# A change to a kernel

A Trainium2 kernel in Tile. Each change is traced through the code before it is run; then its result is given, and at the end why.

## The inputs

From the reference program:

~~~python
D_MODEL = 1024
BATCH = 1
SEQ = 1024
DEPTH = 1
DEC_BATCH = 1
DEC_SEQ = 64
PAST_LEN = 1024
CHUNK = 64
Q_BLOCK = 128
HEAD_DIM = 64
N_HEADS_A = 8
N_KV_A = 2
N_IDX_HEADS = 8
IDX_DIM = 64
TOPK_MAX = 256
N_HEADS_B = 8
MIX_WIDTH = (N_HEADS_A + N_HEADS_B) * HEAD_DIM
ROT_DIM = HEAD_DIM // 4
ROPE_THETA = 500000.0
D_FF = 2816
LN_EPS = 1e-5
ALPHA = (2.0 * DEPTH) ** 0.25
BETA = (8.0 * DEPTH) ** -0.25
COL_SIZES = (N_HEADS_A * HEAD_DIM, N_KV_A * HEAD_DIM, N_KV_A * HEAD_DIM,
             N_IDX_HEADS * IDX_DIM, IDX_DIM, N_IDX_HEADS,
             N_HEADS_B * HEAD_DIM, N_HEADS_B * HEAD_DIM, N_HEADS_B * HEAD_DIM, N_HEADS_B)
N_IN = sum(COL_SIZES)
kernel_name = "hybrid_dsa_fox_streaming_step"
_drawn_inputs = setup_inputs
def setup_inputs(seed: int = 0) -> dict:
    key = jax.random.key(seed)
    ks = jax.random.split(key, 24)
    f32 = jnp.float32
    nrm = lambda k, shape, scale: jax.random.normal(k, shape, f32) * scale
    cache_rows = (DEPTH, DEC_BATCH, PAST_LEN)
    return {
        "x_prompt": nrm(ks[0], (BATCH, SEQ, D_MODEL), 1.0),
        "x_sample": nrm(ks[1], (DEC_BATCH, DEC_SEQ, D_MODEL), 1.0),
        "cache_k_a": nrm(ks[2], cache_rows + (N_KV_A, HEAD_DIM), 1.0),
        "cache_v_a": nrm(ks[3], cache_rows + (N_KV_A, HEAD_DIM), 1.0),
        "cache_kidx_a": nrm(ks[4], cache_rows + (IDX_DIM,), 1.0),
        "cache_k_b": nrm(ks[5], cache_rows + (N_HEADS_B, HEAD_DIM), 1.0),
        "cache_v_b": nrm(ks[6], cache_rows + (N_HEADS_B, HEAD_DIM), 1.0),
        "cache_logf_b": jax.nn.log_sigmoid(jax.random.uniform(ks[7], cache_rows + (N_HEADS_B,), f32, 1.0, 5.0)
                                           + nrm(ks[8], cache_rows + (N_HEADS_B,), 1.0)),
        "w_in": nrm(ks[9], (DEPTH, D_MODEL, N_IN), D_MODEL ** -0.5),
        "b_f": jax.random.uniform(ks[10], (DEPTH, N_HEADS_B), f32, 1.0, 5.0),
        "w_out": nrm(ks[11], (DEPTH, MIX_WIDTH, D_MODEL), BETA * MIX_WIDTH ** -0.5),
        "ln1_g": 1.0 + nrm(ks[12], (DEPTH, D_MODEL), 0.05),
        "ln1_b": nrm(ks[13], (DEPTH, D_MODEL), 0.02),
        "ffn1_w_gate": nrm(ks[14], (DEPTH, D_MODEL, D_FF), D_MODEL ** -0.5),
        "ffn1_w_up": nrm(ks[15], (DEPTH, D_MODEL, D_FF), D_MODEL ** -0.5),
        "ffn1_w_down": nrm(ks[16], (DEPTH, D_FF, D_MODEL), BETA * D_FF ** -0.5),
        "ln2_g": 1.0 + nrm(ks[17], (DEPTH, D_MODEL), 0.05),
        "ln2_b": nrm(ks[18], (DEPTH, D_MODEL), 0.02),
        "ln3_g": 1.0 + nrm(ks[19], (DEPTH, D_MODEL), 0.05),
        "ln3_b": nrm(ks[20], (DEPTH, D_MODEL), 0.02),
        "ffn2_w_gate": nrm(ks[21], (DEPTH, D_MODEL, D_FF), D_MODEL ** -0.5),
        "ffn2_w_up": nrm(ks[22], (DEPTH, D_MODEL, D_FF), D_MODEL ** -0.5),
        "ffn2_w_down": nrm(ks[23], (DEPTH, D_FF, D_MODEL), BETA * D_FF ** -0.5),
    }
def setup_inputs(seed=0):
    import zlib
    import numpy as np
    out = dict(_drawn_inputs(seed))
    spreads = {}
    factors = {'cache_logf_b': 4.972, 'ln2_b': 2.862, 'ln3_b': 2.951}
    for name, (base, spread) in spreads.items():
        noise = np.random.default_rng([zlib.crc32(name.encode()), seed]).standard_normal(out[name].shape)
        drawn = base * np.exp(spread * noise) if base else spread * noise
        out[name] = __import__('jax').numpy.asarray(drawn.astype(out[name].dtype))
    for name, factor in factors.items():
        out[name] = (out[name] * factor).astype(out[name].dtype)
    return out
~~~

## The kernel

This version passes the check below. Parts that the changes do not touch are left out, as marked.

~~~python
import math
from contextlib import ExitStack
import numpy as np
import concourse.bass as bass
import concourse.tile as tile
from concourse import mybir
from concourse._compat import with_exitstack
F32 = mybir.dt.float32
F32R = mybir.dt.float32r
F16 = mybir.dt.float16
I32 = mybir.dt.int32
BF16 = mybir.dt.bfloat16
# ... lines 13 to 19 left out
SEQ = 1024
DEC = 64
PAST = 1024
FF = 2816
NF = FF // P
NT = 9
GN = (384, 384, 320)
HD = 64
# ... lines 28 to 39 left out
def hybrid_step(ctx: ExitStack, tc: tile.TileContext, i, o):
    nc = tc.nc
    V, S, G, PE, DMA = nc.vector, nc.scalar, nc.gpsimd, nc.tensor, nc.sync
# ... lines 43 to 57 left out
    mp = ctx.enter_context(tc.tile_pool(name="mp", bufs=2, side="right"))
    sp = ctx.enter_context(tc.tile_pool(name="sp", bufs=4, side="right"))
    wp = ctx.enter_context(tc.tile_pool(name="wp", bufs=3, side="right"))
    ps = ctx.enter_context(tc.tile_pool(name="ps", bufs=2, space=bass.MemoryType.PSUM))
    dp = ctx.enter_context(tc.tile_pool(name="dp", bufs=1, space=bass.MemoryType.DRAM))
# ... lines 63 to 84 left out
    def split(hi, lo, src):
        S.copy(hi, src)
        V.tensor_tensor(lo, src, f(hi), ALU.subtract)
# ... lines 88 to 95 left out
    def turned(t, z, hf):
        r = rows_of(t)
        pt = (big if wide_[0] else sm)(f"xt{t}_{hf}")
# ... lines 99 to 113 left out
    class Strassen:
# ... lines 115 to 130 left out
        def put(self, t, z, hf, zt=None):
# ... lines 132 to 135 left out
            elif hf == 0:
                self.more()
                self.set("B22", t, turned(t, z, 1))
                G.tensor_tensor(zt[:, 0:512], z[:, 0:512], zt[:, 0:512], ALU.subtract)
                self.set("T1", t, turned(t, zt, 0))
            else:
                G.tensor_tensor(z[:, 0:512], z[:, 512:1024], z[:, 0:512], ALU.subtract)
                G.tensor_tensor(z[:, 512:1024], z[:, 512:1024], zt[:, 0:512], ALU.subtract)
                G.tensor_tensor(zt[:, 512:1024], zt[:, 512:1024], z[:, 512:1024], ALU.subtract)
# ... lines 145 to 150 left out
    def wsplit(src, shape=None, room=None):
        st = wp.tile([P, 1024], F32, tag="st", name="wst")
        DMA.dma_start(st if shape is None else st.rearrange("p (a b) -> p a b", a=shape), src)
        if room is None:
# ... lines 155 to 161 left out
    TT = SEQ + DEC
    def ffn_a(xo, wg, wu, hd, wd, during, pre=()):
# ... lines 164 to 182 left out
        def emit_h(j, keep):
            a11, a22, a12, a21 = keep
            s1, s2, s4 = (xo.tmp() for _ in range(3))
            G.tensor_tensor(s1, a21, a22, ALU.add)
            G.tensor_tensor(s2, s1, a11, ALU.subtract)
            G.tensor_tensor(a21, a11, a21, ALU.subtract)
            G.tensor_tensor(s4, a12, s2, ALU.subtract)
            for nm, c in (("A11", a11), ("A12", a12), ("A22", a22), ("S1", s1), ("S2", s2), ("S3", a21), ("S4", s4)):
                DMA.dma_start(hd[nm][j // 2][j % 2], c)
        def emit_w(j):
# ... lines 193 to 198 left out
            G.tensor_tensor(b11, b12, b11, ALU.subtract)
            G.tensor_tensor(b12, b22, b12, ALU.subtract)
            G.tensor_tensor(b22, b22, b11, ALU.subtract)
            G.tensor_tensor(b21, b21, b22, ALU.subtract)
# ... lines 203 to 206 left out
        def times(g, src):
            V.scalar_tensor_tensor(g, g, 0.5, src, ALU.mult, ALU.mult)
        def body0(pss):
            Rs, Xs, old = [], [], []
            for u in range(2):
                raw = raws.pop((0, u)) if (0, u) in raws else raw_of(wg, wu, 0, u)
                R = []
                for q in range(2):
# ... lines 215 to 219 left out
                    R.append([q4(h_), q4(l_)])
                Rs.append(R)
            step = -(-len(todo) // 7)
            for u in range(2):
# ... lines 224 to 234 left out
                Xs.append(XY)
                old.append(ps_)
# ... lines 237 to 240 left out
            keep = [[None] * 2 for _ in range(2)]
# ... lines 242 to 263 left out
        def body(j, u, keep, pss):
            raw = raw_of(wg, wu, j, u)
            R = []
            for q in range(2):
                h_, l_ = (wp.tile([P, 1024], F32R, tag=tg, name=tg) for tg in ("wh", "wl"))
                split(h_, l_, raw[q].rearrange("p k c -> p (k c)"))
                R.append([q4(h_), q4(l_)])
# ... lines 271 to 273 left out
            for n, (x, y, op) in enumerate(((a21, a22, ALU.add), (None, a11, ALU.subtract),
                                            (a11, a21, ALU.subtract), (a12, None, ALU.subtract))):
                t = q4(mp.tile([P, 512], F32, tag="ssum", name=f"S{n + 1}", bufs=4))
                G.tensor_tensor(t, ss[0] if x is None else x, ss[1] if y is None else y, op)
                ss.append(t)
                hi, lo = (q4(v[:, n, :]) for v in (xo.sh, xo.sl))
                S.copy(hi, t)
                V.tensor_tensor(lo, t, f(hi), ALU.subtract)
            A = parts_of(R)
            S1, S2, S3, S4 = ([q4(v[:, n, :]) for v in (xo.sh, xo.sl)] for n in range(4))
            xy = big(f"fa{j}_{u}")
            X, Y2 = xy[:, 0:512], xy[:, 512:1024]
            Y, Z = sm(f"fy{j}_{u}"), sm(f"fz{j}_{u}")
# ... lines 287 to 339 left out
        for j in range(NJ):
# ... lines 341 to 347 left out
            late.append(sample(j, pss))
# ... lines 349 to 351 left out
    def raw_of(wg, wu, j, u):
        w = (wg, wu)[u]
        out = []
        for q in range(2):
# ... lines 356 to 361 left out
            out.append(st)
# ... lines 363 to 365 left out
    def pump(n=1):
        for _ in range(min(n, len(todo))):
            next(todo.pop(0), None)
    def pump_all():
        pump(len(todo))
    def gemm_b(nk, get, w, pre, post, rate=1, tail=2, room=None, last=False):
        for g in range(3):
# ... lines 373 to 375 left out
            for j in range(3):
                if j < 2:
                    b = big(f"gb{g}_{j}")
                    acc.append((b[:, 0:512], b[:, 512:1024]))
                else:
                    acc.append((sm(f"gb{g}_a"), sm(f"gb{g}_b")))
# ... lines 382 to 387 left out
            def step(k, j):
                (wh, wl), ls = ops[k]
                hi, lo = ls[j]
                seq = [(hi, wh), (hi, wl)] + ([(lo, wh)] if lo is not None else [])
                for n, (lt, wt) in enumerate(seq):
# ... lines 393 to 406 left out
            for j in order:
                for k in range(nk - skew, nk):
                    step(k, j)
                gens.append(post(3 * g + j, acc[j]))
                next(gens[-1])
                if last and g == 2:
                    for _ in gens[-1]:
                        pass
            for j in (0, 0, 0, 1, 1, 1, 0, 0, 2, 2, 2, 1, 1, 2, 2):
                if not last or g < 2:
                    todo.append(gens[j])
# ... lines 418 to 435 left out
    def layer_norm(t, z, acc, gt, bt):
        r = rows_of(t)
        for hf in range(2):
            cs = slice(hf * 512, (hf + 1) * 512)
            V.scalar_tensor_tensor(z[:r, cs], z[:r, cs], ALPHA, acc[hf][:r, :], ALU.mult, ALU.add)
# ... lines 441 to 451 left out
    def ln_tail(t, z, gt, bt, st=None):
        r = rows_of(t)
        done = st is not None
# ... lines 455 to 465 left out
        V.scalar_tensor_tensor(ve[:r, 1:2], rs[:r], ve[:r, 0:1], rs[:r], ALU.mult, ALU.mult)
        V.tensor_scalar(ve[:r, 1:2], ve[:r, 1:2], -0.5, 1.5, ALU.mult, ALU.add)
        V.tensor_tensor(rs[:r], rs[:r], ve[:r, 1:2], ALU.mult)
        yield
        V.scalar_tensor_tensor(z[:r], z[:r], mv[:r, 0:1], gt[:r], ALU.subtract, ALU.mult)
        yield
        V.scalar_tensor_tensor(z[:r], z[:r], rs[:r], bt[:r], ALU.mult, ALU.add)
# ... lines 473 to 478 left out
    h1d = [dp.tile([P, D], F32, name=f"h1d{t}") for t in range(NT)]
    h2d = [dp.tile([P, D], F32, name=f"h2d{t}") for t in range(NT)]
# ... lines 481 to 509 left out
    PAIRS = [(k, min(2, NJ - k)) for k in range(0, NJ, 2)]
    OPS = {"P1": ("A11", "B11"), "P2": ("A12", "B21"), "P3": ("S4", "B22"), "P6": ("S2", "T2"),
           "P5": ("S1", "T1"), "P7": ("S3", "T3"), "P4": ("A22", "T4")}
    def ffn_b(hd, wd, gn, bn, res, emit, last=False):
        wide_[0] = True
        with tc.tile_pool(name="hb", bufs=1, side="left", reuse_waits="tile") as hb_:
# ... lines 516 to 568 left out
            def begin(t, d, acc):
                V.scalar_tensor_tensor(z_of(t, d), z_of(t, d), ALPHA, acc, ALU.mult, ALU.add)
# ... lines 571 to 579 left out
            def evict(p, t, acc):
                if p == "P1":
                    u.append(mp.tile([P, 512], F32, tag="ssum", name=f"u{t}", bufs=4))
# ... lines 583 to 591 left out
                elif p == "P5":
                    add(t, 1, acc)
                    begin(t + 4, 1, acc)
                    todo.extend([finish(t)] * 6)
                elif p == "P7":
# ... lines 597 to 599 left out
                    todo.append(stats_of(t + 4))
                else:
                    add(t + 4, 0, acc)
                    g = finish(t + 4)
                    if last:
                        for _ in g:
                            pass
                    else:
                        todo.extend([g] * 6)
# ... lines 609 to 613 left out
            for p in OPS:
                late = 3 if p == "P4" else 2
                acc = [sm(f"fb{p}_{t}") for t in range(4)]
                if p == "P2":
                    load_s(1)
                for q in range(len(PAIRS)):
# ... lines 620 to 626 left out
                    if p == "P1":
                        rides.append((1, pair(w_src("B12", q), q, ("st", "wh", "wh"), wp)))
                    for d, w in rides:
                        for k in range(PAIRS[q][1]):
                            ks = PAIRS[q][0] + k
                            for h in range(2):
                                mm(samp[:, d * 512:(d + 1) * 512], hold["hs"][:, ks, :], w[h][:, k, :],
                                   p == "P1" and ks + h == 0, p != "P1" and ks + h == NJ)
# ... lines 635 to 641 left out
                if p == "P3":
# ... lines 643 to 646 left out
                    todo.extend([tail8()] * 7)
# ... lines 648 to 650 left out
    for n in range(2):
        hd_ = {nm: [dp.tile([2, P, 512], F32, name=f"hd{n}{nm}_{q}") for q in range(len(PAIRS))]
               for nm in ("A11", "A12", "A22", "S1", "S2", "S3", "S4", "T1", "T2", "T3", "T4")}
        hd_["s"] = dp.tile([2, P, NJ, DEC], F32, name=f"hd{n}s")
        hds.append(hd_)
    hd1, hd2 = hds
    def load_x(xo, wg, wu):
# ... lines 658 to 660 left out
        for n, t in enumerate((0, 1, 2, 3, 8, 4, 5, 6, 7)):
# ... lines 662 to 671 left out
        todo.extend(put(t, hf) for hf in range(2) for t in range(4, 8))
        return pre
    qiT = [dp.tile([4, 2, P, P], F32, name=f"qiT{t}") if t >= 2 else None for t in range(NT)]
    qaT = dp.tile([4, 2, P, TT], F32, name="qaT")
    qbT = dp.tile([4, 2, P, TT], F32, name="qbT")
    kaT = dp.tile([1, 2, P, TT], F32, name="kaT")
    kbT = dp.tile([4, 2, P, TT], F32, name="kbT")
    kacT = dp.tile([1, 2, P, PAST], F32, name="kacT")
    kbcT = dp.tile([4, 2, P, PAST], F32, name="kbcT")
    vaS = dp.tile([TT, 2, 2, HD], F32, name="vaS")
    vbS = dp.tile([TT, 8, 2, HD], F32, name="vbS")
    vacS = dp.tile([PAST, 2, 2, HD], F32, name="vacS")
    vbcS = dp.tile([PAST, 8, 2, HD], F32, name="vbcS")
# ... lines 685 to 689 left out
    movs = dp.tile([8, 2, TT], F32, name="movs")
    stats = dp.tile([8, 2, DEC], F32, name="stats")
    last_c = cst.tile([32, 1], F32, name="last_c")
    def cached_block(a):
        rs_ = slice(a * P, (a + 1) * P)
        kv = wp.tile([P, 1024], F32, tag="st", name="ckv")
        DMA.dma_start(kv[:, 0:512].rearrange("p (h d) -> p h d", h=8), ck_b[rs_])
        DMA.dma_start(kv[:, 512:1024].rearrange("p (h d) -> p h d", h=8), cv_b[rs_])
        pt = sm(f"ckb{a}")
        for q in range(4):
            PE.transpose(pt[:, q * P:(q + 1) * P], kv[:, q * P:(q + 1) * P], ident)
        hl = wp.tile([P, 1024], F32R, tag="wh", name="chl")
        split(hl[:, 0:512], hl[:, 512:1024], pt)
        for s in range(2):
            DMA.dma_start(kbcT[:, s, :, rs_].rearrange("a p t -> p a t"),
# ... lines 705 to 707 left out
        cv = kv[:, 512:1024].rearrange("p (h d) -> p h d", h=8)
        split(vt[:, :, 0, :], vt[:, :, 1, :], cv)
        DMA.dma_start(vbcS[rs_], f(vt))
        yield
        kv = wp.tile([P, 1024], F32, tag="st", name="cka")
        DMA.dma_start(kv[:, 0:128].rearrange("p (h d) -> p h d", h=2), ck_a[rs_])
        DMA.dma_start(kv[:, 128:256].rearrange("p (h d) -> p h d", h=2), cv_a[rs_])
        pt = sm(f"cka{a}")
        PE.transpose(pt[:, 0:P], kv[:, 0:P], ident)
# ... lines 717 to 721 left out
        split(vt[:, :, 0, :], vt[:, :, 1, :], kv[:, 128:256].rearrange("p (h d) -> p h d", h=2))
# ... lines 723 to 758 left out
        return oview(name_s, extra)
    ap_ = tc.tile_pool(name="att", bufs=1, side="left", reuse_waits="tile")
    att = ap_.__enter__()
    s0, s1 = (zp.tile([P, 8 * GN[0]], F32, tag=f"z{q}", name=f"s{q}") for q in range(2))
    kid = zp.tile([P, 2, TT], F32R, tag="z2", name="kid")
    kih, kil = kid[:, 0], kid[:, 1]
    sc = {}
    for tl, bb in ((s0, (6, 7, 8)), (s1, (2, 3, 4, 5))):
        off = 0
        for b in bb:
            n = P * (b + 1) if b < 8 else TT
            sc[b] = tl[:, off:off + n]
            off += n
    junk = s1[:, off:off + TT // 2].bitcast(F16)
    csum = att.tile([P, TT], F16, name="csum")
    chm = att.tile([P, 256], F32, name="chm")
    DMA.dma_start(chm, i["c_chunk"])
    caus = mp.tile([P, 512], F32, tag="hsh", name="caus")[:, 0:P]
    DMA.dma_start(caus, i["c_causal"])
    identr = att.tile([P, P], F32R, name="identr")
    V.tensor_copy(identr, ident)
    causr = att.tile([P, P], F32R, name="causr")
    V.tensor_copy(causr, caus)
    caussr = att.tile([P, DEC], F32R, name="caussr")
    pin_ = tc.tile_pool(name="pin", bufs=1, side="left", reuse_waits="tile")
    pin = pin_.__enter__()
    rope = pin.tile([P, NT, 2, 8], F32, name="rope")
    DMA.dma_start(rope, i["c_rope"])
    causs = pin.tile([P, DEC], F32, name="causs")
    DMA.dma_start(causs, i["c_causal_s"])
    fl = pin.tile([P, NT, 32], F32, name="fl")
    G.memset(fl, 0.0)
# ... lines 791 to 797 stand in the diff
            pw_[0].__exit__(None, None, None)
        pw_[0] = tc.tile_pool(name="piw", bufs=1, side="right", reuse_waits="tile") if n else None
        pw_[1] = pw_[0].__enter__() if n else None
        pw_[2] = n
    weights_pool(328)
    def rope_apply(t, ot, c0, nh):
        r = rows_of(t)
        v = ot[:r, c0:c0 + nh * HD].rearrange("p (h d) -> p h d", h=nh)
        x1, x2 = v[:, :, 0:8], v[:, :, 8:16]
# ... lines 807 to 818 stand in the diff
    TKR = 0.46
    tks = [None, 0.0]
    hp_ = [None]
    nbuf = [2, 2]
    def flush(left=0):
        while len(pend_h) > 2 * left:
            pend_h.pop(0)()
    def load_w(c0, n, store, eng):
        def sp2(hi, lo, src):
            S.copy(hi, src)
            eng.tensor_tensor(lo, src, f(hi), ALU.subtract)
        if store == "w":
            us = []
            for u in range(2):
                st = wp.tile([P, 1024], F32, tag="st", name="wst")
                DMA.dma_start(st.rearrange("p (a b) -> p a b", a=4),
                              w_in[u * 512:(u + 1) * 512, c0:c0 + n].rearrange("(k p) c -> p k c", p=P))
                wh = wp.tile([P, 1024], F32R, tag="wh", name="wh")
                wl = wp.tile([P, 1024], F32R, tag="wl", name="wl")
                sp2(wh, wl, st)
                us.append((wh, wl))
            def wt(k):
                h, l = us[k // 4]
                s = slice((k % 4) * 256, (k % 4) * 256 + n)
                return h[:, s], l[:, s]
        else:
            iwl = pw_[1].tile([P, KD, pw_[2]], F32R, tag="iwl", name="iwl")
            iwh = pw_[1].tile([P, KD, pw_[2]], F32R, tag="iwh", name="iwh")
            for k0, kn in ((0, 2), (2, 2), (4, 2), (6, 2)) if hp_[0] is None else ((0, 3), (3, 3), (6, 2)):
                if hp_[0] is None:
                    st = mp.tile([P, 512], F32, tag="ssum", name="ist", bufs=4)
                else:
# ... lines 851 to 857 left out
    def in_weights(gi):
        if gi < len(groups) and len(groups[gi]) == 6:
            c0, n, store = groups[gi][:3]
            groups[gi].append(load_w(c0, n, store, groups[gi][5]))
    def ot_tile(name):
        if hp_[0] is None:
            return mp.tile([P, 512], F32, tag="ssum", name=name, bufs=4) if name == "o2" else \
                mp.tile([P, 384], F32, tag="hsl", name=name)
        return pin.tile([P, 328], F32, tag="ot", name=name, bufs=5)
    def proj_tile(gi, t, mid=None):
        c0, n, store, handle, hook = groups[gi][:5]
        wt = groups[gi][6]
        r = rows_of(t)
        pt = sm(f"ip{c0}_{t}")
        s0_ = 256 if t < 2 and gi == 1 else 0
        for k in range(KD):
# ... lines 874 to 876 left out
            mm(pt[:, s0_:n], hi, b, False, lo is None and k == KD - 1)
            if lo is not None:
                mm(pt[:, s0_:n], lo, a, False, k == KD - 1)
            if mid is not None and k in (1, 4, 6):
# ... lines 881 to 888 left out
        return [lambda: handle(t, r, ot), (lambda: hook(t)) if hook is not None else (lambda: None)]
    def in_proj(gi, tiles=range(NT), ahead=2, mid=None):
        in_weights(gi)
        for t in tiles:
            h = proj_tile(gi, t, mid)
            if t == ahead:
                in_weights(gi + 1)
            flush(LAG)
            if tks[0] is not None:
                tks[1] += TKR
                while tks[1] >= 1.0:
                    tks[1] -= 1.0
                    next(tks[0], None)
            pend_h.extend(h)
    def tsplit(r, src, npair, scale, dst, c, cs, eng, name):
        pt = (big if hp_[0] is pc else sm)("ts" + name)
# ... lines 905 to 907 left out
        if hp_[0] is None:
# ... lines 909 to 914 left out
        if eng is V:
            V.scalar_tensor_tensor(lo, pv, scale, f(hi), ALU.mult, ALU.subtract)
        else:
# ... lines 918 to 920 left out
            G.tensor_tensor(lo, fv, f(hi), ALU.subtract)
# ... lines 922 to 924 left out
    def vsplit(r, src, nh, dst):
        if hp_[0] is None:
            vt = mp.tile([P, 512], F32R, tag="ssum", name="vt", bufs=4).rearrange("p (h s d) -> p h s d", h=4, s=2)
        else:
            vt = hp_[0].tile([P, 4, 2, HD], F32R, tag="vt", name="vt", bufs=nbuf[1])
        sv = src.rearrange("p (h d) -> p h d", h=nh)
        S.copy(vt[:r, :nh, 0, :], sv)
        G.tensor_tensor(vt[:r, :nh, 1, :], sv, f(vt[:r, :nh, 0, :]), ALU.subtract)
        DMA.dma_start(dst, f(vt[:r, :nh]))
# ... lines 934 to 944 left out
    wi_all = pidx.tile([P, NT, 8], F32, name="wi_all")
    def kdup(hi, lo, src):
        for c in (0, 64):
            S.copy(hi[c:c + 64], src)
            V.tensor_tensor(lo[c:c + 64], src, f(hi[c:c + 64]), ALU.subtract)
    def cached_kidx():
        kcd = pidx.tile([P, 8, HD], F32, tag="qs", name="kcd", bufs=2)
# ... lines 952 to 958 left out
    def idx_scores(t):
# ... lines 960 to 971 left out
        for d0, nn, kh_, kl_, ks in pieces:
            dst = sc[t][:, d0:d0 + nn]
            for h in range(8):
                pq = pq_tile(f"iq{t}_{h}", nn) if nn > 64 else sm(f"iq{t}_{h}_{d0}")
                for c, w in chunks(nn):
                    mm(pq[:, c:c + w], qs[:, h, :], kh_[:, ks + c:ks + c + w], True, False)
                    mm(pq[:, c:c + w], qs[:, h, :], kl_[:, ks + c:ks + c + w], False, True)
                rt = wp.tile([P, 1024], F32, tag="st", name="rt")
                S.activation(rt[:, :nn], pq[:, :nn], AF.Relu)
                if h == 0:
                    V.tensor_scalar(dst, rt[:, :nn], wi_all[:, t, 0:1], None, ALU.mult)
                else:
                    V.scalar_tensor_tensor(dst, rt[:, :nn], wi_all[:, t, h:h + 1], dst, ALU.mult, ALU.add)
# ... lines 985 to 987 left out
    def idx_all():
        for t in range(2, NT):
# ... lines 990 to 992 left out
    def idx_step():
        owed[0] += IDXR / 3.0
        while owed[0] > 0:
            n = next(idx, None)
            if n is None:
                break
            owed[0] -= n
    def h_ki(t, r, ot):
# ... lines 1001 to 1007 left out
        ks = slice(t * P, t * P + r)
        kdup(kih[:, ks], kil[:, ks], pk[:64, :r])
        for c in ((0,) if t < 8 else (0, 64)):
            V.tensor_scalar(wi_all[c:c + r, t, :], ot[:r, 320:328], IDXW, 0.125, ALU.mult, ALU.mult)
# ... lines 1012 to 1021 left out
    def quantile(p):
        a, b = -6.0, 6.0
        for _ in range(60):
# ... lines 1025 to 1033 left out
    def tk_constants():
        for e, (b, n) in enumerate(entries):
# ... lines 1036 to 1049 left out
    def topk():
# ... lines 1051 to 1067 left out
        for e, (b, n) in enumerate(entries):
# ... lines 1069 to 1075 left out
        V.tensor_scalar(sd.bitcast(I32), mv.bitcast(I32)[:, :, 1], 0.5, float(0x1FBD1DF5), ALU.mult, ALU.add)
        for s_ in range(2):
            V.scalar_tensor_tensor(B[:, 2 * s_, ne], sd, (2 * s_ - 1) * KSD, mu, ALU.mult, ALU.add)
            V.tensor_copy(B[:, 2 * s_ + 1, ne], tk_ends[:, s_, ne])
        V.tensor_tensor(T[:, ne], sd, tk_z[:, ne], ALU.mult)
        V.tensor_tensor(T[:, ne], T[:, ne], mu, ALU.add)
        yield
        for k in range(PASSES):
# ... lines 1084 to 1087 left out
            if k < PASSES - 1:
                V.tensor_tensor(nw[:, 1, ne], cnt[:, ne], tk_tg[:, ne], ALU.subtract)
# ... lines 1090 to 1093 left out
                V.tensor_tensor(pr, B[:, 2:4], B[:, 0:2], ALU.subtract)
                V.reciprocal(pr[:, 1, ne], pr[:, 1, ne])
                V.scalar_tensor_tensor(pr[:, 1, ne], B[:, 1, ne], -1.0, pr[:, 1, ne], ALU.mult, ALU.mult)
                V.tensor_tensor(pr[:, 0, ne], pr[:, 0, ne], pr[:, 1, ne], ALU.mult)
# ... lines 1098 to 1104 left out
        def mask_of(m):
# ... lines 1106 to 1108 left out
            G.tensor_scalar(zs[e], sc[b][:, :n], T[:, e:e + 1], -BIG, ALU.is_lt, ALU.mult)
# ... lines 1110 to 1112 left out
        for m, e in enumerate(order):
            b, n = entries[e]
            z = zs[e]
            V.scalar_tensor_tensor(z, sc[b][:, :n], -1.0, z, ALU.mult, ALU.add)
# ... lines 1117 to 1125 left out
        V.tensor_tensor(cnt[:, ne], tk_rk[:, ne], cnt[:, ne], ALU.subtract)
        V.tensor_tensor(q1, tk_iota.rearrange("p (one w) -> p one w", one=1).to_broadcast([P, NE, W1]),
                        wide(cnt[:, ne]), ALU.is_equal)
        V.tensor_tensor(q2, q1, U, ALU.mult)
        V.tensor_reduce(out=thr[:, ne], in_=q2, axis=AX.X, op=ALU.add)
        V.tensor_tensor(q2, U, U[:, :, WIN:W1].to_broadcast([P, NE, W1]), ALU.is_gt)
        V.tensor_tensor(q2, q2, q1, ALU.mult)
        V.tensor_reduce(out=quo[:, ne], in_=q2, axis=AX.X, op=ALU.add)
        V.memset(f(bad), 0.0)
        V.tensor_scalar(bad[:, ne], quo[:, ne], -1.0, 1.0, ALU.mult, ALU.add)
# ... lines 1136 to 1140 left out
        V.tensor_reduce(out=quo[:, ne], in_=q1, axis=AX.X, op=ALU.add)
        V.tensor_tensor(quo[:, ne], quo[:, ne], cnt[:, ne], ALU.subtract)
        V.tensor_scalar(thr[:, ne], thr[:, ne], -1.0, None, ALU.mult)
        V.tensor_reduce(out=flag[:, 0:1], in_=pb[:, 0:8], axis=AX.X, op=ALU.max)
        yield
        rv = nc.values_load(flag[0:1, 0:1], engines=[mybir.EngineType.DVE], min_val=0, max_val=P)
        with tc.If(rv > 0):
# ... lines 1148 to 1152 left out
            V.tensor_scalar(sgn, cnt, float(TOPK), -1.0, ALU.is_lt, ALU.mult)
# ... lines 1154 to 1163 left out
            V.tensor_tensor(thr[:, ne], thr[:, ne], quo[:, ne], ALU.mult)
            count(ALU.is_gt, range(NE), thr)
            V.tensor_scalar(quo, cnt, -1.0, float(TOPK), ALU.mult, ALU.add)
        yield
        for e, (b, n) in enumerate(entries):
# ... lines 1169 to 1172 left out
            V.scalar_tensor_tensor(junk[:, :n], csum[:, :n], quo[:, e:e + 1], junk[:, :n], ALU.is_le, ALU.mult)
            V.scalar_tensor_tensor(s, s, th, junk[:, :n], ALU.is_gt, ALU.add)
            yield
            G.tensor_scalar(s, s, -NEG, NEG, ALU.mult, ALU.add)
    def put(name, t, zc, ap):
        DMA.dma_start(out_rows(name + "_p", name + "_s", True, t)[:, zc:zc + ap.shape[1]], ap)
    def rows(d, t, h0, nh):
        return d[t * P:t * P + rows_of(t), h0:h0 + nh]
    def h_kb(half):
        def h(t, r, ot):
            put("new_k_b", t, half * 256, ot[:r, 0:256])
            tsplit(r, ot, 2, 1.0, kbT, 0, (half * 256, t * P), G, "kb")
# ... lines 1185 to 1189 left out
    def h_vb(half):
        def h(t, r, ot):
            put("new_v_b", t, half * 256, ot[:r, 0:256])
            vsplit(r, ot[:r, 0:256], 4, rows(vbS, t, 4 * half, 4))
# ... lines 1194 to 1196 left out
    def h_qa(half):
        def h(t, r, ot):
            rope_apply(t, ot, 0, 4)
            tsplit(r, ot, 2, 0.125, qaT, 0, (half * 256, t * P), V, "qa")
# ... lines 1201 to 1207 left out
    def log_sigmoid_cum():
        mul, add = ALU.mult, ALU.add
        a = plf.tile([P, NT, 8], F32, tag="ls_a", name="ls_a", bufs=1)
        e = plf.tile([P, NT, 8], F32, tag="ls_e", name="ls_e", bufs=1)
        q = plf.tile([P, NT, 8], F32, tag="ls_q", name="ls_q", bufs=1)
# ... lines 1213 to 1228 left out
        for t in range(NT):
# ... lines 1230 to 1257 left out
        def parts(hi, lo, nhi, nlo, src):
            V.tensor_copy(hi, src)
            V.tensor_tensor(lo, src, f(hi), ALU.subtract)
            V.tensor_scalar(nhi, f(hi), -1.0, None, ALU.mult)
            V.tensor_scalar(nlo, f(lo), -1.0, None, ALU.mult)
        V.tensor_scalar(rel[:64, 0:P], c2, c2[:, 0:1], None, ALU.subtract)
# ... lines 1264 to 1270 left out
        V.tensor_scalar(e3, rr[:64].rearrange("p (b t) -> p b t", b=nb)[:, :, 0:1].to_broadcast([64, nb, P]),
                        c2[:, 0:1], None, ALU.subtract)
# ... lines 1273 to 1284 left out
        V.tensor_scalar(sn_[:8, 0:DEC], sn_[:8, 0:DEC], last[:8, 0:1], None, ALU.subtract)
        V.tensor_scalar(sc_[:8], sc_[:8], last[:8, 0:1], -1.0, ALU.subtract, ALU.mult)
# ... lines 1287 to 1290 left out
        for s, c in ((0, ch), (1, cl)):
            DMA.dma_start(movs[:, s, 0:PAST], f(c[:8]))
            DMA.dma_start(movs[:, s, PAST:TT], f(snr[:, 2 + s]))
# ... lines 1294 to 1300 left out
        [C_QB, 256, "p", h_qb(0), None, G],
        [C_KB + 256, 256, "w", h_kb(1), lambda t: next(lsg, None), V],
        [C_QB + 256, 256, "p", h_qb(1), lambda t: next(lsg, None), V],
        [C_QA, 256, "w", h_qa(0), None, V],
        [C_QA + 256, 256, "p", h_qa(1), None, V],
        [C_KA, 256, "p", h_kva, None, V],
    ]
    tk_constants()
    in_proj(0, (2, 3, 8))
    cached_kidx()
    in_proj(1, (0, 1, 2, 3, 8), -1)
    pump_all()
    in_proj(0, (4, 5, 6, 7), -1)
    in_proj(1, (4, 5, 6, 7), 6)
    for gi in range(2, 4):
        in_proj(gi, mid=idx_step)
    flush()
    for _ in idx:
        pass
    weights_pool(256)
    pidx_.__exit__(None, None, None)
    s2 = zp.tile([P, 2 * TT], F32, tag="z2", name="s2")
    pc_ = tc.tile_pool(name="pc", bufs=2, side="left", reuse_waits="tile")
    pc = pc_.__enter__()
    plf = pc
    hp_[0] = pc
    nbuf[0] = 4
    nbuf[1] = 2
    lsg = log_sigmoid_cum()
    next(lsg)
    tk = topk()
# ... lines 1332 to 1337 stand in the diff
    pend_9 = [proj_tile(9, 0)]
    hp_[0] = hp9
    flush()
    for _ in lsg:
        pass
    pc_.__exit__(None, None, None)
    pin_.__exit__(None, None, None)
    hp_[0] = None
    pz_ = tc.tile_pool(name="pz", bufs=2, side="left", reuse_waits="tile")
# ... lines 1347 to 1353 stand in the diff
    def trow(tT, s, row):
        return tT[row // P, s, row % P:row % P + HD, :]
    def ktiles(c):
        pool, n = home(c)
        return [pool.tile([P, TT], F32R, tag=t, name=t, bufs=n) for t in ("kk", "k2")]
    def qtile(tag):
        return pz.tile([P, SEQ], F32R, tag=tag, name=tag)
    def k_rows(dst, tT, s, row, cT):
        if cT is None:
            DMA.dma_start(f(dst[:, 0:SEQ]), trow(tT, s, row)[:, 0:SEQ])
        else:
            DMA.dma_start(f(dst[:, 0:PAST]), trow(cT, s, row))
            DMA.dma_start(f(dst[:, PAST:TT]), trow(tT, s, row)[:, SEQ:TT])
    def make_k_dup(tT, row, c):
        kh, kl = ktiles(c)
        for s, k in ((0, kh), (1, kl)):
            for c in (0, 64):
                k_rows(k[c:c + 64], tT, s, row, None)
        return kh, kl
    def make_k_hl(tT, row, cT, c, bias=None):
        kk, k2 = ktiles(c)
        for s in range(2):
            k_rows(kk[64 * s:64 * s + 64], tT, s, row, cT)
        k_rows(k2[0:64], tT, 0, row, cT)
        if bias is not None:
            m, nr = bias
            DMA.dma_start(f(k2[64:66, 0:m.shape[1]]), m)
            DMA.dma_start(f(k2[66:66 + nr, 0:m.shape[1]]), cmv[0:nr, 0:m.shape[1]])
        return kk, k2
    def make_q(tT, row, tag):
        qs = qtile(tag)
# ... lines 1385 to 1387 left out
    def make_q_b(h):
        qq, q2 = qtile("qq"), qtile("q2")
        for c in (0, 64):
            DMA.dma_start(f(qq[c:c + 64]), trow(qbT, 0, h * HD)[:, 0:SEQ])
        DMA.dma_start(f(q2[0:64]), trow(qbT, 1, h * HD)[:, 0:SEQ])
# ... lines 1393 to 1395 left out
    def make_v(vS, h, vc, c):
        pool, n = home(c)
        vs = pool.tile([P, 8, 2, HD], F32R, tag="vs", name="vs", bufs=n)
        DMA.dma_start(f(vs), (vS[0:SEQ] if vc is None else vc)[:, h].rearrange("(a p) s d -> p a s d", p=P))
        if vc is None:
            return vs, None
        vn = px.tile([DEC, 2, HD], F32R, tag="vsn", name="vsn", bufs=3)
        DMA.dma_start(f(vn), vS[SEQ:TT, h])
        return vs, vn
# ... lines 1405 to 1408 left out
    def normalise(su, *parts):
        last_dve[:] = [V.reciprocal(su, su).ins]
        for e in parts:
            G.tensor_scalar(e, e, su, 1.0, ALU.mult, ALU.mult)
# ... lines 1413 to 1416 left out
    def attn_soft(ht, qp, ops):
        es = []
        su2 = sp.tile([P, 2], F32, tag="su", name="su")
        for b in (2 * qp, 2 * qp + 1):
            n = P * (b + 1)
            pq = pq_tile(f"pq{ht}_{b}", n)
            bs = slice(b * P, (b + 1) * P)
            for c, w in chunks(n):
                if ops["fox"]:
                    diag = c + w == n
                    mm(pq[:, c:c + w], ops["qq"][:, bs], ops["kk"][:, c:c + w], True, False)
                    mm(pq[:, c:c + w], ops["q2"][:84, bs], ops["k2"][:84, c:c + w], False, not diag)
                    if diag:
                        mm(pq[:, n - P:n], identr, causr, False, True)
                else:
                    mm(pq[:, c:c + w], ops["qs"][:, bs], ops["kh"][:, c:c + w], True, False)
                    mm(pq[:, c:c + w], ops["qs"][:, bs], ops["kl"][:, c:c + w], False, True)
            e = e_tile()
            mx = sp.tile([P, 1], F32, tag="mx", name="mx")
            su = su2[:, b % 2:b % 2 + 1]
            if ops["fox"]:
                V.tensor_reduce(out=mx, in_=pq[:, :n], axis=AX.X, op=ALU.max, negate=True)
                last_act[:] = [S.activation(e[:, :n], pq[:, :n], AF.Exp, bias=mx, scale=1.0, accum_out=su).ins]
            else:
                bi = sc[b] if b >= 2 else chm[:, 256 - n:256]
                V.tensor_tensor_reduce(e[:, :n], pq[:, :n], bi, -1.0, BIG, ALU.add, ALU.min, mx)
                last_act[:] = [S.activation(e[:, :n], e[:, :n], AF.Exp, bias=mx, scale=-1.0, accum_out=su).ins]
            es.append(e)
        last_dve[:] = [V.reciprocal(su2, su2).ins]
        for q in range(2):
            n = P * (2 * qp + q + 1)
            G.tensor_scalar(es[q][:, :n], es[q][:, :n], su2[:, q:q + 1], 1.0, ALU.mult, ALU.mult)
        return es
    PVLAG = 2
    pvq = []
    def pv_push(fn):
        pvq.append(fn)
        while len(pvq) > PVLAG:
# ... lines 1455 to 1461 stand in the diff
    def fetch_out():
        for q in range(3):
            for c in range(2):
                tm = mp.tile([P, 512], F32, tag="ssum", name="kept", bufs=4)
                DMA.dma_start(tm, attd[q][:, c * 512:(c + 1) * 512])
                yield
                for g in range(2):
                    put_out(xh[2 * c + g][:, 4 + q, :], xl[2 * c + g][:, 4 + q, :], tm[:, g * 256:g * 256 + 256])
                    yield
    def attn_pv(ht, qp, ops, es):
        vs = ops["vs"]
        kx, pb = ht // 2, 64 * (ht % 2)
        b0, b1 = 2 * qp, 2 * qp + 1
        box = {}
        def pv(k2, last, pp):
            if k2 == 0:
                box["acc"] = sm(f"acc{ht}_{qp}")
            acc = box["acc"]
            for hl in range(2):
                mm(acc[:, 0:256], vst(vs, k2), pp[:, hl * 512:hl * 512 + 256], k2 == 0 and hl == 0, False)
            for hl in range(2):
                if last:
                    mm(acc[:, 128:256], vst(vs, k2 + 1), pp[:, hl * 512 + 256:hl * 512 + 384], False, hl == 1)
                else:
                    mm(acc[:, 0:256], vst(vs, k2 + 1), pp[:, hl * 512 + 256:hl * 512 + 512], False, False)
            if not last:
                return
            tm = mp.tile([P, 512], F32, tag="hsh", name="tm")
            pr = slice(pb, pb + 64)
            S.copy(tm[pr, 0:256], acc[64:128, 0:256])
            V.tensor_tensor(tm[pr, 0:256], acc[0:64, 0:256], tm[pr, 0:256], ALU.add)
# ... lines 1493 to 1499 stand in the diff
            pt = sm(f"pt{ht}_{qp}_{k2}")
            lst = [(es[0], k2), (es[1], k2)] + ([] if last else [(es[0], k2 + 1)]) + [(es[1], k2 + 1)]
            for m, (e, kt) in enumerate(lst):
                PE.transpose(pt[:, m * P:(m + 1) * P], e[:, kt * P:(kt + 1) * P], ident)
            w = len(lst) * P
            pp = wp.tile([P, 1024], F32R, tag="wl", name="pp")
            split(pp[:, :w], pp[:, 512:512 + w], pt[:, :w])
            pv_push(lambda k2=k2, last=last, pp=pp: pv(k2, last, pp))
    def make_q_s(tT, row, fox):
        qa = px.tile([P, 2, P], F32R, tag="qsa", name="qsa", bufs=1)
        qb = px.tile([P, 2, P], F32R, tag="qsb", name="qsb", bufs=1)
        if fox is not None:
            G.memset(f(qa), 0.0)
            G.memset(f(qb), 0.0)
        for h in range(2):
            u = 0 if fox is None else h
            cs = slice(h * DEC, (h + 1) * DEC)
            for c in (0, 64):
                DMA.dma_start(f(qa[c:c + 64, u, cs]), trow(tT, 0, row + h * HD)[:, SEQ:TT])
            DMA.dma_start(f(qb[0:64, u, cs]), trow(tT, 1, row + h * HD)[:, SEQ:TT])
            if fox is not None:
                DMA.dma_start(f(qb[64:66, u, cs]), cmv[0:2, 0:DEC])
                DMA.dma_start(f(qb[66:68, u, cs]), stats[2 * fox + h])
        return qa, qb
    def sample_soft(kx, kvs, qab, fox):
        qa, qb = qab
        pq = big(f"sq{kx}")
        pn = sm(f"sn{kx}")
        kr = 64 if fox is None else 68
        for dst, c, s, w in ((pq, 0, 0, 512), (pq, 512, 512, 512), (pn, 0, 1024, 64)):
            seq = []
            for h in ((0,) if fox is None else (0, 1)):
                kk, k2, _ = kvs[h]
                seq += [(qa[:, h, :], kk[:, s:s + w]), (qb[:kr, h, :], k2[:kr, s:s + w])]
            if fox is not None and s == 1024:
                seq.append((identr, caussr))
            for m, (lt, rt) in enumerate(seq):
# ... lines 1537 to 1542 left out
        if fox is not None:
# ... lines 1544 to 1559 left out
    def sample_pv(kx, kvs, ex):
        e, en = ex
        shared = kvs[0] is kvs[1]
        pps = []
        for k4 in range(0, NT, 4):
            kts = range(k4, min(NT, k4 + 4))
            r = rows_of(kts[0])
            w = len(kts) * P
            pt = sm(f"spt{kx}_{k4}")
            for m, kt in enumerate(kts):
# ... lines 1570 to 1572 left out
            pps.append(pp)
            if k4 < 8:
                pv_push(lambda: None)
        def pv():
            av = sm(f"sacc{kx}")[:, 0:256].rearrange("p (s n) -> p s n", s=2)
            for h in ((0,) if shared else (0, 1)):
                n0, n1 = (0, 128) if shared else (64 * h, 64 * h + 64)
                for kt in range(NT):
                    r, m = rows_of(kt), kt % 4
                    pp = pps[kt // 4].rearrange("p (s x) -> p s x", s=2)
                    mm(av[:, :, n0:n1], vst(kvs[h][2], kt), pp[:r, :, m * P + n0:m * P + n1], kt == 0, kt == NT - 1)
            tm = mp.tile([P, 512], F32, tag="hsh", name="stm")
            tv = tm[:, 0:128].rearrange("p (s n) -> p s n", s=2)
            for h in range(2):
                pr, hs = slice(64 * h, 64 * h + 64), slice(64 * h, 64 * h + 64)
                S.copy(tv[pr], av[64:128, :, hs])
                V.tensor_tensor(tv[pr], av[0:64, :, hs], tv[pr], ALU.add)
            G.tensor_tensor(tm[:, 0:64], tm[:, 0:64], tm[:, 64:128], ALU.add)
            split(xs[0][:, kx, 0:DEC], xs[0][:, kx, DEC:P], tm[:, 0:64])
        pv_push(pv)
    def prep_b(h, c):
        def prep(ops):
            ops["kk"], ops["k2"] = make_k_hl(kbT, h * HD, None, c, (movd[h], 18))
            ops["qq"], ops["q2"] = make_q_b(h)
            ops["vs"] = make_v(vbS, h, None, c)
            ops["fox"] = True
        return prep
    kva = {}
    def prep_a(h, c):
        def prep(ops):
            kv = h // 4
            ops["fox"] = False
            if h % 4 == 0:
                kva[kv] = make_k_dup(kaT, kv * HD, c)
            ops["qs"] = make_q(qaT, h * HD, ("qq", "q2")[h % 2])
            if h % 4 == 0:
                kva[kv] += (make_v(vaS, kv, None, c),)
            ops["kh"], ops["kl"], ops["vs"] = kva[kv]
# ... lines 1611 to 1627 stand in the diff
        return (lambda: attn_soft(ht, qp, ops), lambda es: attn_pv(ht, qp, ops, es))
    def u_sample(kx, ops):
# ... lines 1630 to 1653 stand in the diff
        jn, un = flat[fi]
        soft, pv = jobs[jn][2][un]
        pend.append((pv, soft()))
    def proj_ahead(gi, t):
        while len(pend_9) > 1:
# ... lines 1659 to 1674 stand in the diff
                weights_pool(0)
                px_ = tc.tile_pool(name="px", bufs=1, side="right", reuse_waits="tile")
                px = px_.__enter__()
            jobs[prepped][0](jobs[prepped][1])
            prepped += 1
        if jn == A_JOB and un == 0:
            for _ in tk:
                pass
        soft_of(fi)
        steps += PER
        while steps >= 1.0:
            steps -= 1.0
            with tc.issue_after(last_dve[0]), tc.issue_after(last_act[0]):
                next(tk, None)
        if len(pend) > AHEAD:
            p, es = pend.pop(0)
            p(es)
        credit += SHARE
        while credit >= 1.0 and ahead_q:
            credit -= 1.0
            nx = ahead_q.pop(0)
            if nx is None:
                in_weights(10)
            else:
                pv_push(lambda nx=nx: proj_ahead(*nx))
        if jn > A_JOB:
            next(kept, None)
    for p, es in pend:
        p(es)
    while pvq:
        pvq.pop(0)()
    for _ in kept:
# ... lines 1707 to 1727 left out
    xo2.append(Strassen(xe))
# ... lines 1729 to 1748 left out
def _constants():
    f32 = np.float32
    inv = (f32(500000.0) ** (-np.arange(8, dtype=f32) * f32(2.0) / f32(16.0))).astype(f32)
    pos = np.zeros((NT, P), f32)
    pos.reshape(-1)[:SEQ + DEC] = np.arange(SEQ + DEC, dtype=f32)
    ang = (pos[:, :, None] * inv[None, None, :]).astype(f32).astype(np.float64)
    rope = np.stack([np.cos(ang), np.sin(ang)], axis=2).astype(f32)
# ... lines 1756 to 1764 left out
    return {
        "c_ident": np.eye(P, dtype=f32),
        "c_rope": np.ascontiguousarray(rope.transpose(1, 0, 2, 3)),
# ... lines 1768 to 1772 left out
def kernel(**inputs):
# ... lines 1774 to 1787 left out
    return tuple(r.results[0][name] for name, _ in _OUTS)
~~~

## The check

Each version is built for the chip and then run in the instruction-level simulator with its race detector on. The run must end, and the outputs must be finite and agree with the reference within bounds. A version can fail by a data race, a semaphore race, a deadlock, NaN or inf, wrong values, a read of memory that it has not written, or a refusal by the build. The simulator fills memory that was never written with NaN and refuses most reads of bytes that still belong to an earlier tile. Tile gives a tile its slot at its first write; tiles of one tag take their slots in the order in which the code first writes them, while other ready work may be reordered; a deadlock over slots is found when the kernel is built.

## Change 1, to the kernel above

~~~diff
--- before.py
+++ after.py
@@ -791,7 +791,7 @@
     bfb = pin.tile([P, 8], F32, name="bfb")
     DMA.dma_start(bfb, i["b_f"].to_broadcast([P, 8]))
     V.tensor_copy(caussr, causs)
-    rp_ = [pin, 4, rope]
+    rp_ = [pin, 4, rope, G]
     pw_ = [None, None, 0]
     def weights_pool(n):
         if pw_[0] is not None:
@@ -807,12 +807,13 @@
         cosb = rp_[2][:r, t, 0:1, :].to_broadcast([r, nh, 8])
         sinb = rp_[2][:r, t, 1:2, :].to_broadcast([r, nh, 8])
         a, b = (rp_[0].tile([P, 4, 8], F32, tag=n, name=n, bufs=rp_[1]) for n in ("ra", "rb"))
-        G.tensor_tensor(a[:r, :nh], x1, sinb, ALU.mult)
-        G.tensor_tensor(b[:r, :nh], x2, sinb, ALU.mult)
-        G.tensor_tensor(x1, x1, cosb, ALU.mult)
-        G.tensor_tensor(x2, x2, cosb, ALU.mult)
-        G.tensor_tensor(x1, x1, b[:r, :nh], ALU.subtract)
-        G.tensor_tensor(x2, x2, a[:r, :nh], ALU.add)
+        E = rp_[3]
+        E.tensor_tensor(a[:r, :nh], x1, sinb, ALU.mult)
+        E.tensor_tensor(b[:r, :nh], x2, sinb, ALU.mult)
+        E.tensor_tensor(x1, x1, cosb, ALU.mult)
+        E.tensor_tensor(x2, x2, cosb, ALU.mult)
+        E.tensor_tensor(x1, x1, b[:r, :nh], ALU.subtract)
+        E.tensor_tensor(x2, x2, a[:r, :nh], ALU.add)
     pend_h = []
     LAG = 2
     IDXR = 2700
@@ -1332,6 +1333,8 @@
     next(tk)
     tks[0] = tk
     for gi in range(4, 9):
+        if gi == 8:
+            rp_[3] = V
         in_proj(gi)
     hp9 = hp_[0]
     hp_[0] = None
@@ -1347,7 +1350,7 @@
     pz = pz_.__enter__()
     rope9 = pz.tile([P, NT, 2, 8], F32, name="rope9", bufs=1)
     DMA.dma_start(rope9, i["c_rope"])
-    rp_[:] = [pz, 2, rope9]
+    rp_[:] = [pz, 2, rope9, V]
     px_, px = None, None
     def home(c):
         return (pz, 2) if c == "z" else (px, 1)
@@ -1455,7 +1458,7 @@
             pvq.pop(0)()
     KEPT = range(8, 14)
     attd = [dp.tile([P, SEQ], F32, name=f"attd{q}") for q in range(3)]
-    ahead_q = []
+    ahead_q, left_q = [], []
     def put_out(hi, lo, src):
         G.tensor_scalar(hi, src, 1.0, 1.0, ALU.mult, ALU.mult)
         G.tensor_tensor(lo, src, f(hi), ALU.subtract)
@@ -1493,7 +1496,7 @@
             if ht in KEPT:
                 DMA.dma_start(attd[kx - 4][pr, qp * 256:qp * 256 + 256], tm[pr, 0:256])
             else:
-                assert not ahead_q
+                assert not left_q
                 put_out(xh[qp][pr, kx, :], xl[qp][pr, kx, :], tm[pr, 0:256])
         for k2 in range(0, b1 + 1, 2):
             last = k2 == b0
@@ -1611,17 +1614,17 @@
         return prep
     def prep_bs(j, c):
         def prep(ops):
-            ops["kvs"] = [make_k_hl(kbT, h * HD, kbcT, c, (movs[h], 2)) + (make_v(vbS, h, vbcS, c),)
-                          for h in (2 * j, 2 * j + 1)]
             ops["q", 4 + j] = make_q_s(qbT, 2 * j * HD, j)
+            ks = [make_k_hl(kbT, h * HD, kbcT, c, (movs[h], 2)) for h in (2 * j, 2 * j + 1)]
+            ops["kvs"] = [k + (make_v(vbS, 2 * j + n, vbcS, c),) for n, k in enumerate(ks)]
             ops["fox"] = j
         return prep
     def prep_as(kv, c):
         def prep(ops):
+            for j in (2 * kv, 2 * kv + 1):
+                ops["q", j] = make_q_s(qaT, 2 * j * HD, None)
             one = make_k_hl(kaT, kv * HD, kacT, c) + (make_v(vaS, kv, vacS, c),)
             ops["kvs"] = (one, one)
-            for j in (2 * kv, 2 * kv + 1):
-                ops["q", j] = make_q_s(qaT, 2 * j * HD, None)
             ops["fox"] = None
         return prep
     def u_prompt(ht, qp, ops):
@@ -1630,24 +1633,25 @@
         return (lambda: sample_soft(kx, ops["kvs"], ops["q", kx], ops["fox"]), lambda e: sample_pv(kx, ops["kvs"], e))
     def job_b(h, c="z"):
         ops = {}
-        return (prep_b(h, c), ops, [u_prompt(8 + h, qp, ops) for qp in range(4)])
+        return (prep_b(h, c), ops, [u_prompt(8 + h, qp, ops) for qp in range(4)], 3)
     def job_bs(j, c="z"):
         ops = {}
-        return (prep_bs(j, c), ops, [u_sample(4 + j, ops)])
+        return (prep_bs(j, c), ops, [u_sample(4 + j, ops)], 4)
     def job_a(h, c="z"):
         ops = {}
-        return (prep_a(h, c), ops, [u_prompt(h, qp, ops) for qp in range(4)])
+        return (prep_a(h, c), ops, [u_prompt(h, qp, ops) for qp in range(4)], 3)
     def job_as(kv, c="z"):
         ops = {}
-        return (prep_as(kv, c), ops, [u_sample(j, ops) for j in (2 * kv, 2 * kv + 1)])
+        return (prep_as(kv, c), ops, [u_sample(j, ops) for j in (2 * kv, 2 * kv + 1)], 4)
     jobs = [job_b(h) for h in range(7)] + [job_b(7, "x"), job_bs(0), job_a(0, "x"), job_bs(1), job_a(1), job_bs(2),
-            job_a(2), job_bs(3), job_a(3), job_as(0), job_a(4), job_as(1), job_a(5), job_a(6), job_a(7)]
+            job_a(2), job_bs(3), job_a(3), job_as(0), job_a(4), job_a(5), job_as(1), job_a(6), job_a(7)]
     X_JOB, A_JOB = 7, 9
     AHEAD = 2
-    PER = 0.8
-    SHARE = 0.72
+    PER = 0.4
+    COVER = 4
+    SHARE = 0.66
     steps, credit = 0.0, 0.0
-    flat = [(jn, un) for jn, (_, _, units) in enumerate(jobs) for un in range(len(units))]
+    flat = [(jn, un) for jn, job in enumerate(jobs) for un in range(len(job[2]))]
     pend = []
     kept = fetch_out()
     def soft_of(fi):
@@ -1659,16 +1663,20 @@
             for fn in pend_9.pop(0):
                 fn()
         pend_9.append(proj_tile(gi, t))
+        left_q.pop(0)
     jobs[0][0](jobs[0][1])
     prepped = 1
-    proj_ahead(9, 1)
-    proj_ahead(9, 2)
-    ahead_q.extend([(9, t) for t in range(3, NT)] + [None] * 2 + [(10, t) for t in range(NT)])
+    for t in range(1, COVER):
+        left_q.append(t)
+        proj_ahead(9, t)
+    ahead_q.extend([(9, t) for t in range(COVER, NT)] + [None] * 2 + [(10, t) for t in range(NT)])
+    left_q.extend(q for q in ahead_q if q is not None)
     for fi, (jn, un) in enumerate(flat):
-        look = flat[min(len(flat) - 1, fi + 2)][0]
-        while prepped <= max(look, jn):
+        while prepped < len(jobs) and fi >= flat.index((prepped, 0)) - jobs[prepped][3]:
             if prepped == X_JOB:
-                assert not ahead_q
+                while left_q:
+                    assert not ahead_q
+                    pvq.pop(0)()
                 while pend_9:
                     for fn in pend_9.pop(0):
                         fn()
~~~

### Trace

1. Hunks in order.
- `rp_` gains a fourth entry `G`.
- `rope_apply` issues its six `tensor_tensor` on `E = rp_[3]` (tags ra, rb, and the `ot` columns).
- `rp_[3] = V` from gi 8 on; `rp_[:]` then becomes `[pz, 2, rope9, V]`.
- `left_q` joins `ahead_q`, and the assert in `attn_pv` now tests `left_q`.
- `prep_bs` and `prep_as` are reordered: `make_q_s` (px tags qsa, qsb, bufs 1) comes first, then kk/k2, then vs/vsn.
- Job tuples get a lead of 3 or 4. Job_a(5) and job_as(1) swap.
- PER drops 0.8 to 0.4 and SHARE 0.72 to 0.66; COVER is 4.
- `flat` indexes `job[2]`, `proj_ahead` pops `left_q`, and prep is triggered by lead.
- The X_JOB prep drains `left_q` through `pvq`.

2. Is rope legal on V? Both inputs of each instruction are SBUF fp32: `ot` was a GpSimd operand, and GpSimd cannot access PSUM, so `ot` is in SBUF. All slices are `[:r]` and start at partition 0, so no instruction has two SBUF inputs in different quadrants. Handlers of group 7 still in `pend_h` when `rp_[3] = V` is set are `h_qb(1)` and do not call `rope_apply`. The list has four entries at both assignments before `rp_[3]` is read. Tile tracks `x1`, `x2`, `a`, `b` across engines, so the read-after-write pairs on V get their semaphores. Closed for the printed users of `rp_`.

3. Unit numbers.
- Jobs 0 to 6 hold fi 0..27, job 7 holds 28..31, job 8 is 32.
- Job 9 holds 33..36, job 10 is 37, job 11 holds 38..41, job 12 is 42.
- Job 13 holds 43..46, job 14 is 47, job 15 holds 48..51, job 16 is 52,53.
- Job 17 holds 54..57, job 18 holds 58..61, job 19 is 62,63.
- Job 20 holds 64..67, job 21 holds 68..71.

Prep points: job j at 4j-3 for 1..7 (1, 5, ..., 25), then 28, 30, 33, 35, 38, 40, 43, 45, 48, 51, 55, 58, 61, 65. They are increasing and each precedes its job's first unit. `flat.index` is only evaluated with `prepped < len(jobs)`.

4. `left_q` accounting. The prologue runs t = 1, 2, 3, each append matched by the pop in `proj_ahead`. `ahead_q` then has 5 + 2 + 9 = 16 items and `left_q` 14. Every non-None item causes one `proj_ahead` and one pop, so it ends at zero.

5. Is `ahead_q` empty when `prepped == X_JOB`? The prep is at the top of fi 25, after 25 increments: 25 * 0.66 = 16.5, so 16 items are popped by the end of fi 24. Float error is far below 0.5. If `left_q` still holds an item, its lambda is in `pvq`, so `pvq.pop(0)()` finds it before the list runs out. The inner assert holds.

6. The assert in `attn_pv` fires for ht outside 8..13. The first such ht is 14 (job 6, fi 24). `len(pend) > AHEAD` pops a unit two steps later, so its pvs come at fi 26, after the drain of fi 25. All projections that read `xh`/`xl` as layer input are thus emitted before `put_out` overwrites them. Ht 15 and ht 0..7 come later still.

7. Group 10 weights. Groups 9 and 10 are both "p" in `piw` with bufs 1. If `in_weights(10)` ran while `proj_tile(9, 8)` sat in `pvq`, an old tile would be read behind a new one. Item 5, (9,8), pops at 8 increments (5.28), fi 7. Item 6, None, needs 6/0.66 = 9.09, so 10 increments, fi 9. At fi 8 the unit popped is 6, with qp 2 and three pushes, which exceeds PVLAG 2 and runs (9,8). Item 8, (10,0), comes at fi 12. The order is right, and `weights_pool(0)` follows the last (10,8).

8. Bytes read before written? Job 9 preps at fi 30 and reads `kaT`, `vaS`, `qaT`, written by handlers of groups 8 to 10. The X_JOB branch at fi 25 empties `pend_9`, so the stores precede the loads in code. Px exists from fi 25, before the first `make_q_s` at fi 28. In `prep_bs`, `make_k_hl` returns a tuple, so `k + (make_v(...),)` keeps (kk, k2, (vs, vn)) with head `2 * j + n`. Shapes are unchanged.

9. Slots of kk/k2. At prep j (fi 4j-3) all softs of job j-2 are emitted. Job 8 takes both z slots at fi 28, from jobs 5 and 6, last soft 27. Jobs 10, 12 and 14 (fi 33, 38, 43) replace pairs last read at 32, 37, 42. Job 9 takes the single px kk at fi 30 while softs 30 and 31 of job 7 are still to come. Those softs need only job 7 tiles, already written, so no cycle forms.

10. Slots of vs. Prep j writes a third vs while pvs 4j-6 and 4j-5 of job j-2 are still to be emitted. Those pvs need e tiles, transposes and pp, none behind the new vs. The kk and q loads now precede vs in the bs prep, so soft does not sit behind it. The wait is finite.

11. Is the moved `make_q_s` in `prep_as` a deadlock? It writes q0 and then q1 with qsa and qsb at bufs 1. Q1 needs the release of q0, whose reader is soft 52, and that soft needs kk/k2 whose DMAs now follow q1 in code. On a strictly in-order stalled queue this would be a cycle. However, slots are assigned at first write, order is held within a tag, and ready work of other tags may go ahead. The kk slots were last used by job 14 (soft 47), so those loads are ready and soft 52 can run before q1. The same holds for job 19: its q0 needs soft 53, its kk the slot of job 16 (job 17 keeps the other). This closes by the slot rule, but it is the riskiest place.

12. The swap. Job 18 needs `kva[1]`, made by job 17 at fi 51. Its q2 tile follows job 15's and job 20's qq follows job 17's, two slots each. Job 19 takes one kk and one vs, so two z slots suffice.

13. Topk at PER 0.4 advances less per unit, and whatever may then remain is drained at fi 33 before `soft_of(33)`, the first reader of the masks in `sc`. How many steps remain and where the `tc.If` falls depends on unseen lines. An `If` is one schedulable unit, and the pending loads depend on nothing in it.

14. Weighing: asserts, weight reuse and data order close with numbers. The riskiest access is q1's write into the single qsa slot ahead of kk, closed by in-order first writes applying per tag, here not between qsa and kk. A remaining fault would most likely be a build deadlock there or around the `If`. The forecast is a pass.

Verdict before the run: it passes the check (chance of passing: 79 in 100).

### Result

The version passed the check. It also gave the right result on a Trainium2 chip.

## Why change 1 passed

A near version produced NaN or inf:

~~~text
NonfiniteError: vaS_245 has 8192 nan elements, 100%
~~~

From that version to this one:

~~~diff
--- before.py
+++ after.py
@@ -1459,5 +1459,5 @@
     KEPT = range(8, 14)
     attd = [dp.tile([P, SEQ], F32, name=f"attd{q}") for q in range(3)]
-    ahead_q = []
+    ahead_q, left_q = [], []
     def put_out(hi, lo, src):
         G.tensor_scalar(hi, src, 1.0, 1.0, ALU.mult, ALU.mult)
@@ -1497,5 +1497,5 @@
                 DMA.dma_start(attd[kx - 4][pr, qp * 256:qp * 256 + 256], tm[pr, 0:256])
             else:
-                assert not ahead_q
+                assert not left_q
                 put_out(xh[qp][pr, kx, :], xl[qp][pr, kx, :], tm[pr, 0:256])
         for k2 in range(0, b1 + 1, 2):
@@ -1664,13 +1664,18 @@
                 fn()
         pend_9.append(proj_tile(gi, t))
+        left_q.pop(0)
     jobs[0][0](jobs[0][1])
     prepped = 1
     for t in range(1, COVER):
+        left_q.append(t)
         proj_ahead(9, t)
     ahead_q.extend([(9, t) for t in range(COVER, NT)] + [None] * 2 + [(10, t) for t in range(NT)])
+    left_q.extend(q for q in ahead_q if q is not None)
     for fi, (jn, un) in enumerate(flat):
         while prepped < len(jobs) and fi >= flat.index((prepped, 0)) - jobs[prepped][3]:
             if prepped == X_JOB:
-                assert not ahead_q
+                while left_q:
+                    assert not ahead_q
+                    pvq.pop(0)()
                 while pend_9:
                     for fn in pend_9.pop(0):
~~~

The point most likely to break is the X_JOB prep at fi 25, which empties `pend_9` and closes the weights pool. `ahead_q` holds 16 items. After fi 23 the credit total is 24 × 0.66 = 15.84, and after fi 24 it is 16.5, so the last item, (10, 8), leaves `ahead_q` at the end of fi 24. `pv_push` with `PVLAG = 2` keeps it in `pvq`.

The near version's `assert not ahead_q` therefore passes while the projection has not been traced. `pend_9` is drained without it. It runs later and appends handlers that no printed line calls afterwards, so `h_kva` for t = 8 very likely never stores its rows of `vaS`.

The message fits. `vS[SEQ:TT, h]` in `make_v` is 64 × 2 × 64 = 8192 elements, all NaN, which is the new-row read of `prep_as`. That the read belongs to job 16 is likely, since the message names only the tensor.

Here `while left_q:` with `pvq.pop(0)()` runs (10, 8) before `pend_9` is emptied. The deciding rule comes from the code: a popped item is not yet a traced one. The NaN fill is the checker's.

The trace in hindsight. The forecast was right. Step 5 decided it ("its lambda is in `pvq`"), with step 8 putting the stores before the loads. Neither says that (10, 8) really is waiting at fi 25, and step 14 ranks the `qsa` slot as riskiest instead.

Step 13 is false in "`soft_of(33)`, the first reader of the masks in `sc`": unit 33 has qp 0, so b is 0 and 1 and reads `chm`. The first reader is unit 34, with b = 2 and 3.

Step 13 also rested on left-out lines of `topk`, and step 11 on the general slot rule. The pass settles both doubts for this build: no slot deadlock at `make_q_s`, none around the `tc.If`.

To carry over. When queued work passes through a second, lagging queue, check before draining its results or closing its pool that the work was actually executed, not only removed from the first queue; compute which item is still in the lagging queue at that iteration.
